# A change to a kernel

A Trainium2 kernel in Tile. Each change is traced through the code before it is run; then its result is given, and at the end why.

## The inputs

From the reference program:

~~~python
D_MODEL = 1024
BATCH = 1
SEQ = 2048
DEPTH = 1
CHUNK = 64
N_MIXERS = 4
EPS = 1e-6
GLA_HEADS = 4
GLA_DK = (D_MODEL // 2) // GLA_HEADS
GLA_DV = D_MODEL // GLA_HEADS
GLA_GATE_RANK = 16
GLA_TAU = 16.0
GLA_IN = 2 * GLA_HEADS * GLA_DK + 2 * GLA_HEADS * GLA_DV + GLA_GATE_RANK
POOL_WINDOWS = (2, 4, 8, 16)
POOL_GROUPS = len(POOL_WINDOWS)
POOL_GW = D_MODEL // POOL_GROUPS
SSD_DINNER = 2 * D_MODEL
SSD_HEADDIM = 64
SSD_HEADS = SSD_DINNER // SSD_HEADDIM
SSD_GROUPS = 4
SSD_HPG = SSD_HEADS // SSD_GROUPS
SSD_STATE = 128
SSD_CONV = 4
SSD_CONV_DIM = SSD_DINNER + 2 * SSD_GROUPS * SSD_STATE
SSD_IN = SSD_DINNER + SSD_CONV_DIM + SSD_HEADS
SB_HEADS = 16
SB_HEADDIM = D_MODEL // SB_HEADS
SB_QBLOCK = 128
FFN_DIM = 2816
FFN_CONV = 3
kernel_name = 'hybrid_chunk_causal_encoder'
~~~

The reference program's inputs, by name, type and shape:

~~~text
x: float32 [1, 2048, 1024]
mix_norm_w: float32 [1, 1024]
ffn_norm_w: float32 [1, 1024]
final_norm_w: float32 [1024]
gla_w_in: float32 [1, 1024, 3088]
gla_w_gate2: float32 [1, 16, 512]
gla_b_gate: float32 [1, 512]
gla_norm_w: float32 [1, 1024]
gla_w_out: float32 [1, 1024, 1024]
pool_w: float32 [0, 4, 256, 256]
pool_b: float32 [0, 4, 256]
pool_scale: float32 [0, 1024]
ssd_w_in: float32 [0, 1024, 5152]
ssd_conv_w: float32 [0, 4, 3072]
ssd_conv_b: float32 [0, 3072]
ssd_dt_bias: float32 [0, 32]
ssd_a_log: float32 [0, 32]
ssd_d: float32 [0, 32]
ssd_norm_w: float32 [0, 2048]
ssd_w_out: float32 [0, 2048, 1024]
sb_w_qkv: float32 [0, 1024, 3072]
sb_w_out: float32 [0, 1024, 1024]
ffn_w_up: float32 [1, 1024, 5632]
ffn_conv_w: float32 [1, 3, 5632]
ffn_conv_b: float32 [1, 5632]
ffn_w_down: float32 [1, 2816, 1024]
~~~

## The kernel

This version passes the check below. Lines that stand in the diff are not repeated here, as marked.

~~~python
# ... lines 1 to 3 stand in the diff
from concourse import mybir
from concourse.masks import make_identity
from concourse._compat import with_exitstack
F32 = mybir.dt.float32
F32R = mybir.dt.float32r
BF16 = mybir.dt.bfloat16
AF = mybir.ActivationFunctionType
ALU = mybir.AluOpType
P = 128
EPS = 1e-6
def f32(ap):
    return ap.bitcast(F32)
@with_exitstack
def hybrid_kernel(
    ctx: ExitStack,
    tc: tile.TileContext,
    x: bass.AP,
    mix_norm_w: bass.AP,
    ffn_norm_w: bass.AP,
    final_norm_w: bass.AP,
    w_in: bass.AP,
    w_gate2: bass.AP,
    b_gate: bass.AP,
    gla_norm_w: bass.AP,
    w_out: bass.AP,
    w_up: bass.AP,
    conv_w: bass.AP,
    conv_b: bass.AP,
    w_down: bass.AP,
    out: bass.AP,
):
    nc = tc.nc
    x = x[0]
    out = out[0]
    w_in, w_gate2, gla_norm_w, w_out = w_in[0], w_gate2[0], gla_norm_w[0], w_out[0]
    w_up, conv_w, conv_b, w_down = w_up[0], conv_w[0], conv_b[0], w_down[0]
    S, D = x.shape
    F = w_down.shape[0]
    H, DK, DV, RANK = 4, 128, 256, 16
    CH = 64
    T = 512
    NB = S // T
    NT = T // P
    KT = D // P
    NF = F // P
# ... lines 49 to 55 stand in the diff
    sp = ctx.enter_context(tc.tile_pool(name="sp", bufs=1))
    ps = ctx.enter_context(tc.tile_pool(name="ps", bufs=4, space=bass.MemoryType.PSUM))
    def mm_ps(name):
        return ps.tile([P, 512], F32, tag="mm", name=name, bufs=4)
    def aux_ps(name):
# ... lines 61 to 132 stand in the diff
            nc.vector.tensor_sub(lo, src, f32(hi))
# ... lines 134 to 158 stand in the diff
        nc.vector.tensor_scalar(var, ssq, 1.0 / n, EPS, op0=ALU.mult, op1=ALU.add)
        rstd = sp.tile([P, 1], F32, tag="rstd", name=f"rstd_{name}", bufs=4)
        nc.gpsimd.tensor_tensor(rstd, var, neghalf, op=ALU.pow)
        return rstd
    def norm_weight(w, name):
        nw = sp.tile([P, D], F32, tag="nw", name=f"nw_{name}", bufs=1)
        nc.sync.dma_start(nw, w.partition_broadcast(P))
        return nw
    def transpose_split(src, hi, lo, tt, name):
        for g in range(KT // 4):
            pt = aux_ps(f"pt_{name}_{g}")
            for j in range(4):
                kt = 4 * g + j
                nc.tensor.transpose(pt[:, j * P:(j + 1) * P], src[:, kt * P:(kt + 1) * P], ident)
# ... lines 173 to 377 stand in the diff
            t = sp.tile([P, 512], F32, tag="t2k", name=f"t_{n}", bufs=5)
            nc.scalar.activation(t, pu, AF.Identity, scale=cw[:, 2, c:c + 1], bias=cw[:, 3, c:c + 1])
            nc.gpsimd.tensor_copy(halo[:, c, :], u[:, T:T + 2])
            nc.vector.scalar_tensor_tensor(t, u[:, 0:T], cw[:, 0, c:c + 1], t, op0=ALU.mult, op1=ALU.add)
            nc.vector.scalar_tensor_tensor(t, u[:, 1:T + 1], cw[:, 1, c:c + 1], t, op0=ALU.mult, op1=ALU.add)
            if i == 0:
# ... lines 384 to 445 stand in the diff
    "ffn_w_up", "ffn_conv_w", "ffn_conv_b", "ffn_w_down",
]
_OUTS = [((1, 2048, 1024), "float32")]
def kernel(**inputs):
    import numpy as _np
    import concourse.bacc as _bacc
    import concourse.tile as _tile
    from concourse import mybir as _mybir
    from concourse.bass_utils import run_bass_kernel_spmd as _run
    nc = _bacc.Bacc("TRN2", target_bir_lowering=False, num_devices=1, dynamic_dma_scratch_size=1024)
    arrays, args = {}, []
    for name in _INS:
        a = _np.ascontiguousarray(inputs[name])
        arrays[f"in_{name}_dram"] = a
        args.append(nc.dram_tensor(f"in_{name}_dram", a.shape, _mybir.dt.from_np(a.dtype), kind="ExternalInput").ap())
    for i, (shape, dtype) in enumerate(_OUTS):
        dt = _mybir.dt.from_np(_np.dtype(dtype))
        args.append(nc.dram_tensor(f"out_{i}_dram", shape, dt, kind="ExternalOutput").ap())
    with _tile.TileContext(nc) as tc:
        hybrid_kernel(tc, *args)
    r = _run(nc, [arrays], core_ids=[0])
    got = tuple(r.results[0][f"out_{i}_dram"] for i in range(len(_OUTS)))
    return got[0]
~~~

## The check

Each version is built for the chip and then run in the instruction-level simulator with its race detector on. The run must end, and the outputs must be finite and agree with the reference within bounds. A version can fail by a data race, a semaphore race, a deadlock, NaN or inf, wrong values, a read of memory that it has not written, or a refusal by the build. The simulator fills memory that was never written with NaN and refuses most reads of bytes that still belong to an earlier tile. Tile gives a tile its slot at its first write; tiles of one tag take their slots in the order in which the code first writes them, while other ready work may be reordered; a deadlock over slots is found when the kernel is built.

## Change 1, to the kernel above

~~~diff
--- before.py
+++ after.py
@@ -1,3 +1,5 @@
+import heapq
+import itertools
 from contextlib import ExitStack
 import concourse.bass as bass
 import concourse.tile as tile
@@ -49,7 +51,15 @@
     NCH = T // CH
     QSCALE = float(DK) ** -0.5
     ITAU = 1.0 / 16.0
-    GRP = 4
+    GRP = 2
+    WB = 24
+    AB = 8
+    RB = 3
+    PACE = 1.8
+    WX = 1
+    DLY = 4.0
+    NLY = 5.5
+    TB1 = 8.0
     cst = ctx.enter_context(tc.tile_pool(name="cst", bufs=1))
     hp = ctx.enter_context(tc.tile_pool(name="hp", bufs=1))
     wp = ctx.enter_context(tc.tile_pool(name="wp", bufs=1))
@@ -61,72 +71,73 @@
         return ps.tile([P, 512], F32, tag="aux", name=name, bufs=4)
     ident = cst.tile([P, P], F32, name="ident")
     make_identity(nc, ident)
-    later_f = sp.tile([P, 512], F32, tag="t2k", name="later_f", bufs=5)
-    nc.gpsimd.memset(later_f[:, :P], 1.0)
-    nc.gpsimd.affine_select(
-        out=later_f[:, :P], in_=later_f[:, :P], compare_op=ALU.is_gt, fill=0.0,
-        base=0, pattern=[[-1, P]], channel_multiplier=1,
-    )
-    nc.gpsimd.memset(later_f[CH:P, 0:CH], 0.0)
-    later = cst.tile([P, P], F32R, name="later")
-    nc.vector.tensor_copy(later, later_f[:, :P])
-    IW = 2 * NCH - 2
-    ind_f = sp.tile([P, 512], F32, tag="t2k", name="ind_f", bufs=5)
-    nc.gpsimd.memset(ind_f[:, :IW], 0.0)
-    nc.gpsimd.memset(ind_f[0:CH, NCH - 2:NCH - 1], 1.0)
-    nc.gpsimd.memset(ind_f[CH:P, NCH - 1:NCH], 1.0)
-    inchunk = cst.tile([P, IW], F32R, name="inchunk")
-    nc.vector.tensor_copy(inchunk, ind_f[:, :IW])
     neghalf = cst.tile([P, 1], F32, name="neghalf")
     nc.gpsimd.memset(neghalf, -0.5)
-    w2raw = sp.tile([P, 512], F32, tag="t2k", name="w2raw", bufs=5)
-    for i in range(6):
-        nc.sync.dma_start(w2raw[i * RANK:(i + 1) * RANK, :], w_gate2)
-    for i in range(2):
-        nc.sync.dma_start(w2raw[96 + i:97 + i, :], b_gate)
-    w2s = cst.tile([P, 512], F32R, name="w2s")
-    nc.vector.tensor_copy(w2s[0:98, :], w2raw[0:98, :])
-    nc.vector.tensor_sub(w2s[64:96, :], w2raw[64:96, :], f32(w2s[64:96, :]))
-    nc.vector.tensor_sub(w2s[96:98, :], w2raw[96:98, :], f32(w2s[96:98, :]))
-    nc.vector.tensor_copy(w2s[96:97, :], w2raw[96:97, :])
-    GC = 2 * H * DK + 2 * H * DV
-    wgraw = cst.tile([P, KT, RANK], F32, name="wgraw")
-    nc.sync.dma_start(wgraw, w_in[:, GC:GC + RANK].rearrange("(kt p) c -> p kt c", p=P))
-    wghl = cst.tile([P, KT, 96], F32R, name="wghl")
-    wgh0 = cst.tile([P, KT, 96], F32R, name="wgh0")
-    nc.gpsimd.memset(f32(wgh0), 0.0)
-    for i in range(3):
-        nc.vector.tensor_copy(wghl[:, :, 32 * i:32 * i + 16], wgraw)
-        nc.vector.tensor_copy(wgh0[:, :, 32 * i:32 * i + 16], wgraw)
-        nc.vector.tensor_sub(
-            wghl[:, :, 32 * i + 16:32 * i + 32], wgraw, f32(wghl[:, :, 32 * i:32 * i + 16])
+    later = cst.tile([P, P], F32R, name="later")
+    IW = 2 * NCH - 2
+    inchunk = cst.tile([P, IW], F32R, name="inchunk")
+    def masks():
+        later_f = sp.tile([P, 512], F32, tag="t2k", name="later_f", bufs=5)
+        nc.gpsimd.memset(later_f[:, :P], 1.0)
+        nc.gpsimd.affine_select(
+            out=later_f[:, :P], in_=later_f[:, :P], compare_op=ALU.is_gt, fill=0.0,
+            base=0, pattern=[[-1, P]], channel_multiplier=1,
         )
+        nc.gpsimd.memset(later_f[CH:P, 0:CH], 0.0)
+        nc.vector.tensor_copy(later, later_f[:, :P])
+        ind_f = sp.tile([P, 512], F32, tag="t2k", name="ind_f", bufs=5)
+        nc.gpsimd.memset(ind_f[:, :IW], 0.0)
+        nc.gpsimd.memset(ind_f[0:CH, NCH - 2:NCH - 1], 1.0)
+        nc.gpsimd.memset(ind_f[CH:P, NCH - 1:NCH], 1.0)
+        nc.vector.tensor_copy(inchunk, ind_f[:, :IW])
     cw = cst.tile([P, 4, 2 * NF], F32, name="cw")
     nwT = cst.tile([P, KT], F32, name="nwT")
-    rows = sp.tile([P, 512], F32, tag="t2k", name="rows", bufs=5)
-    for k in range(3):
-        nc.sync.dma_start(rows[:2 * NF, k * P:(k + 1) * P], conv_w[k].rearrange("(f p) -> f p", p=P))
-    nc.sync.dma_start(rows[:2 * NF, 3 * P:4 * P], conv_b.rearrange("(f p) -> f p", p=P))
-    rows2 = sp.tile([P, 512], F32, tag="t2k", name="rows2", bufs=5)
-    nc.sync.dma_start(rows2[:KT, :P], gla_norm_w.rearrange("(f p) -> f p", p=P))
-    pt = aux_ps("pt_c")
-    for k in range(4):
-        nc.tensor.transpose(pt[:, k * 2 * NF:(k + 1) * 2 * NF], rows[:2 * NF, k * P:(k + 1) * P], ident[:2 * NF, :2 * NF])
-    nc.vector.tensor_copy(cw.rearrange("p a b -> p (a b)"), pt[:, :8 * NF])
-    pt = aux_ps("pt_n")
-    nc.tensor.transpose(pt[:, :KT], rows2[:KT, :P], ident[:KT, :KT])
-    nc.vector.tensor_copy(nwT, pt[:, :KT])
+    def vectors():
+        rows = sp.tile([P, 512], F32, tag="t2k", name="rows", bufs=5)
+        for k in range(3):
+            nc.sync.dma_start(rows[:2 * NF, k * P:(k + 1) * P], conv_w[k].rearrange("(f p) -> f p", p=P))
+        nc.sync.dma_start(rows[:2 * NF, 3 * P:4 * P], conv_b.rearrange("(f p) -> f p", p=P))
+        rows2 = sp.tile([P, 512], F32, tag="t2k", name="rows2", bufs=5)
+        nc.sync.dma_start(rows2[:KT, :P], gla_norm_w.rearrange("(f p) -> f p", p=P))
+        pt = aux_ps("pt_c")
+        for k in range(4):
+            nc.tensor.transpose(pt[:, k * 2 * NF:(k + 1) * 2 * NF], rows[:2 * NF, k * P:(k + 1) * P], ident[:2 * NF, :2 * NF])
+        nc.vector.tensor_copy(cw.rearrange("p a b -> p (a b)"), pt[:, :8 * NF])
+        pt = aux_ps("pt_n")
+        nc.tensor.transpose(pt[:, :KT], rows2[:KT, :P], ident[:KT, :KT])
+        nc.vector.tensor_copy(nwT, pt[:, :KT])
+    w2s = cst.tile([P, 512], F32R, name="w2s")
+    wghl = cst.tile([P, KT, 96], F32R, name="wghl")
+    def gate_weights():
+        w2raw = sp.tile([P, 512], F32, tag="t2k", name="w2raw", bufs=5)
+        for i in range(6):
+            nc.sync.dma_start(w2raw[i * RANK:(i + 1) * RANK, :], w_gate2)
+        for i in range(2):
+            nc.sync.dma_start(w2raw[96 + i:97 + i, :], b_gate)
+        nc.vector.tensor_copy(w2s[0:98, :], w2raw[0:98, :])
+        nc.vector.tensor_sub(w2s[64:96, :], w2raw[64:96, :], f32(w2s[64:96, :]))
+        nc.vector.tensor_sub(w2s[96:98, :], w2raw[96:98, :], f32(w2s[96:98, :]))
+        nc.vector.tensor_copy(w2s[96:97, :], w2raw[96:97, :])
+        GC = 2 * H * DK + 2 * H * DV
+        wgraw = cst.tile([P, KT, RANK], F32, name="wgraw")
+        nc.sync.dma_start(wgraw, w_in[:, GC:GC + RANK].rearrange("(kt p) c -> p kt c", p=P))
+        for i in range(3):
+            nc.vector.tensor_copy(wghl[:, :, 32 * i:32 * i + 16], wgraw)
+            nc.vector.tensor_sub(
+                wghl[:, :, 32 * i + 16:32 * i + 32], wgraw, f32(wghl[:, :, 32 * i:32 * i + 16])
+            )
     state = [cst.tile([P, DV], F32, name=f"state{h}") for h in range(H)]
-    for h in range(H):
-        nc.gpsimd.memset(state[h], 0.0)
     halo = cst.tile([P, 2 * NF, 2], F32, name="halo")
-    nc.gpsimd.memset(halo, 0.0)
     gstk = cst.tile([P, T], F32R, name="gstk")
-    nc.gpsimd.memset(f32(gstk[96:98, :]), 1.0)
     qhi = cst.tile([P, NT, 3 * CH], F32R, name="qhi")
     qlo = cst.tile([P, NT, 3 * CH], F32R, name="qlo")
-    nc.gpsimd.memset(f32(qhi[:, :, CH:2 * CH]), 0.0)
-    nc.gpsimd.memset(f32(qlo[:, :, CH:2 * CH]), 0.0)
+    def fills():
+        for h in range(H):
+            nc.gpsimd.memset(state[h], 0.0)
+        nc.gpsimd.memset(halo, 0.0)
+        nc.gpsimd.memset(f32(gstk[96:98, :]), 1.0)
+        nc.gpsimd.memset(f32(qhi[:, :, CH:2 * CH]), 0.0)
+        nc.gpsimd.memset(f32(qlo[:, :, CH:2 * CH]), 0.0)
     def split(hi, lo, src, scale=None):
         if scale is None:
             nc.scalar.copy(hi, src)
@@ -134,25 +145,58 @@
         else:
             nc.scalar.activation(hi, src, AF.Copy, scale=scale)
             nc.vector.scalar_tensor_tensor(lo, src, scale, f32(hi), op0=ALU.mult, op1=ALU.subtract)
-    def load_split(src, shape, name, scales=None):
-        raw = wp.tile([P, 1024], F32, tag="raw", name=f"raw_{name}", bufs=3)
-        n, m = shape
-        rv = raw[:, :n * m].rearrange("p (a b) -> p a b", b=m)
-        nc.sync.dma_start(rv, src)
-        step = max(1, 512 // m)
-        if n == 1:
-            step = 1
-        pieces = []
-        for i in range(0, n, step):
-            w = step * m
-            hi = wp.tile([P, 512], F32R, tag="w", name=f"wh_{name}_{i}", bufs=26)
-            lo = wp.tile([P, 512], F32R, tag="w", name=f"wl_{name}_{i}", bufs=26)
-            split(hi[:, :w], lo[:, :w], raw[:, i * m:i * m + w], None if scales is None else scales[i])
-            for j in range(step):
-                pieces.append((hi[:, j * m:(j + 1) * m], lo[:, j * m:(j + 1) * m]))
-        return pieces
-    def rstd_of(src, n, name):
-        junk = sp.tile([P, 1024], BF16, tag="junk", name=f"junk_{name}", bufs=1)
+    class Weights:
+        def __init__(self):
+            self.specs, self.raws, self.out = [], {}, {}
+            self.emitted, self.loaded, self.freed, self.credit = 0, 0, 0, 0.0
+            self.first, self.count = {}, {}
+        def add(self, key, loads):
+            self.first[key] = 2 * len(self.specs)
+            self.count[key] = 2 * len(loads)
+            for i, (ds, scales) in enumerate(loads):
+                self.specs.append((f"{key}_{i}", ds, scales))
+        def load(self):
+            if self.loaded < len(self.specs):
+                n, ds, _ = self.specs[self.loaded]
+                raw = wp.tile([P, 2, 512], F32, tag="raw", name=f"raw_{n}", bufs=RB)
+                for view, src in ds:
+                    nc.sync.dma_start(view(raw), src)
+                self.raws[self.loaded] = raw
+                self.loaded += 1
+        def emit(self):
+            i = self.emitted
+            n, _, scales = self.specs[i // 2]
+            while self.loaded <= i // 2:
+                self.load()
+            raw = self.raws[i // 2]
+            hi = wp.tile([P, 512], F32R, tag="w", name=f"wh_{n}_{i % 2}", bufs=WB)
+            lo = wp.tile([P, 512], F32R, tag="w", name=f"wl_{n}_{i % 2}", bufs=WB)
+            split(hi, lo, raw[:, i % 2, :], None if scales is None else scales[i % 2])
+            self.out[i] = (hi, lo)
+            self.emitted += 1
+            if i % 2 == 1:
+                del self.raws[i // 2]
+                while self.loaded < self.emitted // 2 + RB:
+                    if self.loaded >= len(self.specs):
+                        break
+                    self.load()
+        def get(self, key, j=None):
+            f, n = self.first[key], self.count[key]
+            j = n - 1 if j is None else j
+            while self.emitted <= f + j:
+                self.emit()
+            return self.out[f + j]
+        def free(self, n=1):
+            self.freed += n
+        def pace(self, us):
+            self.credit = min(self.credit + us / PACE, 1.5)
+            while self.credit >= 1 and self.emitted < 2 * len(self.specs) and 2 * (self.emitted - self.freed) + 2 + WX <= WB:
+                self.credit -= 1
+                self.emit()
+    W = Weights()
+    def rstd_of(src, n, name, junk=None):
+        if junk is None:
+            junk = sp.tile([P, 1024], BF16, tag="t2k", name=f"junk_{name}", bufs=5)
         ssq = sp.tile([P, 1], F32, tag="ssq", name=f"ssq_{name}", bufs=4)
         nc.scalar.activation(junk[:, :n], src, AF.Square, accum_out=ssq)
         var = sp.tile([P, 1], F32, tag="var", name=f"var_{name}", bufs=4)
@@ -173,205 +217,242 @@
             pv = pt.rearrange("p (a b) -> p a b", b=P)
             sl = (slice(None), slice(4 * g, 4 * g + 4), slice(tt * P, (tt + 1) * P))
             split(hi[sl], lo[sl], pv)
-    def mm3(ps_ap, pairs):
-        n = len(pairs)
+        ready.add(name)
+    seq = itertools.count()
+    clock = {"now": 0.0, "busy": False}
+    delayed = []
+    def later_do(us, fn):
+        heapq.heappush(delayed, (clock["now"] + us, next(seq), fn))
+        if us <= 0:
+            adv(0)
+    def adv(us):
+        clock["now"] += us
+        if clock["busy"]:
+            return
+        clock["busy"] = True
+        W.pace(us)
+        while delayed and delayed[0][0] <= clock["now"]:
+            heapq.heappop(delayed)[-1]()
+        clock["busy"] = False
+    ready = set()
+    def need(*what):
+        while not ready.issuperset(what):
+            heapq.heappop(delayed)[-1]()
+    def mm3(ps_ap, n, pairs, used=None):
         for i, ((ah, al), (bh, bl)) in enumerate(pairs):
             nc.tensor.matmul(ps_ap, ah, bl, start=(i == 0), stop=False)
             nc.tensor.matmul(ps_ap, al, bh, start=False, stop=False)
             nc.tensor.matmul(ps_ap, ah, bh, start=False, stop=(i == n - 1))
-    delayed = []
-    def later_do(n, fn):
-        delayed.append([n, fn])
-    def tick():
-        for d in delayed:
-            d[0] -= 1
-        while delayed and delayed[0][0] <= 0:
-            delayed.pop(0)[1]()
-    def flush():
-        while delayed:
-            delayed.pop(0)[1]()
-    def phase_a(b):
-        hT = (
-            hp.tile([P, KT, T], F32R, tag="hTh", name=f"hTh_{b}"),
-            hp.tile([P, KT, T], F32R, tag="hTl", name=f"hTl_{b}"),
-        )
-        nw = norm_weight(mix_norm_w, f"mix{b}")
-        for tt in range(NT):
-            xt = sp.tile([P, D], F32, tag="x", name=f"x_{b}_{tt}", bufs=2)
-            nc.sync.dma_start(xt, x[b * T + tt * P:b * T + (tt + 1) * P, :])
-            rstd = rstd_of(xt, D, f"a{b}_{tt}")
-            nc.vector.scalar_tensor_tensor(xt, xt, rstd, nw, op0=ALU.mult, op1=ALU.mult)
-            transpose_split(xt, hT[0], hT[1], tt, f"a{b}_{tt}")
-        return hT
-    def phase_b(b, hT):
+            if used is not None:
+                used(i)
+            adv(3 * 0.216 * ps_ap.free_size() / 512)
+    def big(name):
+        return hp.tile([P, KT, T], F32R, tag="big", name=name, bufs=4)
+    def load_x(b, tt, tag="x"):
+        xt = sp.tile([P, D], F32, tag=tag, name=f"{tag}_{b}_{tt}", bufs=2 if tag == "x" else NT)
+        nc.sync.dma_start(xt, x[b * T + tt * P:b * T + (tt + 1) * P, :])
+        return xt
+    def phase_a(b, tt, hT, nw, xt, h, us):
+        rstd = rstd_of(xt, D, f"a{b}_{tt}", h if h is not xt else None)
+        nc.vector.scalar_tensor_tensor(h, xt, rstd, nw, op0=ALU.mult, op1=ALU.mult)
+        later_do(us, lambda: transpose_split(h, hT[0], hT[1], tt, f"a{b}_{tt}"))
+    gate = {}
+    def phase_b1(b, hT):
+        need(*(f"a{b}_{tt}" for tt in range(NT)))
         pg = mm_ps(f"pg_{b}")
         for kt in range(KT):
             nc.tensor.matmul(pg[:96, :], wghl[:, kt, :], hT[0][:, kt, :], start=(kt == 0), stop=False)
-            nc.tensor.matmul(pg[:96, :], wgh0[:, kt, :], hT[1][:, kt, :], start=False, stop=(kt == KT - 1))
+            nc.tensor.matmul(pg[:96, :], wghl[:, kt, :], hT[1][:, kt, :], start=False, stop=(kt == KT - 1))
         nc.scalar.copy(gstk[0:96, :], pg[0:96, :])
         nc.vector.tensor_sub(gstk[32:64, :], pg[32:64, :], f32(gstk[32:64, :]))
-        pge = aux_ps(f"pge_{b}")
-        E = sp.tile([P, NT, H * DK], F32, tag="E", name=f"E_{b}")
+    def phase_b2(b, t0, t1, t2):
+        dec = sp.tile([P, H, NCH], F32, tag="dec", name=f"dec_{b}")
+        E2 = [sp.tile([P, 2, H * DK], F32, tag="x", name=f"E_{b}_{i}", bufs=2) for i in range(NT // 2)]
+        E = [E2[tt // 2][:, tt % 2, :] for tt in range(NT)]
+        es, pzs, L, pges = [], [], [], []
+        def softplus():
+            for tt in range(NT):
+                pz = aux_ps(f"pz_{b}_{tt}")
+                nc.tensor.matmul(pz, gstk[0:98, tt * P:(tt + 1) * P], w2s[0:98, :], start=True, stop=True)
+                e = sp.tile([P, 512], F32, tag="t2k", name=f"e_{b}_{tt}", bufs=5)
+                nc.scalar.activation(e, pz, AF.Abs)
+                nc.scalar.activation(e, e, AF.Exp, scale=-1.0)
+                es.append(e)
+                pzs.append(pz)
+            for tt in range(NT):
+                nc.scalar.activation(es[tt], es[tt], AF.Ln, bias=1.0)
+                nc.vector.scalar_tensor_tensor(es[tt], pzs[tt], 0.0, es[tt], op0=ALU.min, op1=ALU.subtract)
+            for tt in range(2):
+                halves(tt)
+        def halves(tt):
+            lh = hp.tile([P, T], F32R, tag="oa", name=f"lh_{b}_{tt}", bufs=AB)
+            ll = hp.tile([P, T], F32R, tag="oa", name=f"ll_{b}_{tt}", bufs=AB)
+            split(lh, ll, es[tt])
+            L.append((lh, ll))
+        def sums(tt):
+            if tt + 2 < NT:
+                halves(tt + 2)
+            pd = mm_ps(f"pd_{b}_{tt}")
+            for i in range(2):
+                nc.tensor.matmul(pd, later, L[tt][1 - i], start=(i == 0), stop=(i == 1))
+            if tt == 0:
+                pges.append(aux_ps(f"pge_{b}"))
+            ind = inchunk[:, NCH - 2 - 2 * tt:2 * NCH - 2 - 2 * tt]
+            for i in range(2):
+                nc.tensor.matmul(pges[0][:NCH, :], ind, L[tt][1 - i], start=(tt == 0 and i == 0), stop=(tt == NT - 1 and i == 1))
+            nc.scalar.activation(E[tt], pd, AF.Exp, scale=ITAU)
+        def ends():
+            dc = sp.tile([P, 512], F32, tag="t2k", name=f"dc_{b}", bufs=5)
+            nc.scalar.activation(dc[:NCH, :], pges[0][:NCH, :], AF.Exp, scale=ITAU)
+            later_do(1.5, lambda: decs(dc))
+        def decs(dc):
+            pt = aux_ps(f"pdec_{b}")
+            for h in range(H):
+                nc.tensor.transpose(pt[:, h * NCH:(h + 1) * NCH], dc[:NCH, h * DK:(h + 1) * DK], ident[:NCH, :NCH])
+            nc.vector.tensor_copy(dec.rearrange("p a b -> p (a b)"), pt[:, :H * NCH])
+            for r in gate["raw"]:
+                nc.scalar.activation(r, r, AF.Silu)
+            gate["open"] = True
+            ready.add(f"gates{b}")
+        later_do(t0, softplus)
         for tt in range(NT):
-            pz = mm_ps(f"pz_{b}_{tt}")
-            nc.tensor.matmul(pz, gstk[0:98, tt * P:(tt + 1) * P], w2s[0:98, :], start=True, stop=True)
-            e = sp.tile([P, 512], F32, tag="t2k", name=f"e_{b}_{tt}", bufs=5)
-            nc.scalar.activation(e, pz, AF.Abs)
-            nc.scalar.activation(e, e, AF.Exp, scale=-1.0)
-            nc.scalar.activation(e, e, AF.Ln, bias=1.0)
-            nc.vector.scalar_tensor_tensor(e, pz, 0.0, e, op0=ALU.min, op1=ALU.subtract)
-            lh = sp.tile([P, 512], F32R, tag="t2k", name=f"lh_{b}_{tt}", bufs=5)
-            ll = sp.tile([P, 512], F32R, tag="t2k", name=f"ll_{b}_{tt}", bufs=5)
-            split(lh, ll, e)
-            pd = mm_ps(f"pd_{b}_{tt}")
-            nc.tensor.matmul(pd, later, ll, start=True, stop=False)
-            nc.tensor.matmul(pd, later, lh, start=False, stop=True)
-            ind = inchunk[:, NCH - 2 - 2 * tt:2 * NCH - 2 - 2 * tt]
-            nc.tensor.matmul(pge[:NCH, :], ind, ll, start=(tt == 0), stop=False)
-            nc.tensor.matmul(pge[:NCH, :], ind, lh, start=False, stop=(tt == NT - 1))
-            nc.scalar.activation(E[:, tt, :], pd, AF.Exp, scale=ITAU)
-        dc = sp.tile([P, 512], F32, tag="t2k", name=f"dc_{b}", bufs=5)
-        nc.scalar.activation(dc[:NCH, :], pge[:NCH, :], AF.Exp, scale=ITAU)
-        pt = aux_ps(f"pdec_{b}")
-        for h in range(H):
-            nc.tensor.transpose(pt[:, h * NCH:(h + 1) * NCH], dc[:NCH, h * DK:(h + 1) * DK], ident[:NCH, :NCH])
-        dec = sp.tile([P, H, NCH], F32, tag="dec", name=f"dec_{b}")
-        nc.vector.tensor_copy(dec.rearrange("p a b -> p (a b)"), pt[:, :H * NCH])
+            later_do(t0 + t1 + t2 * tt, lambda tt=tt: sums(tt))
+        later_do(t0 + t1 + t2 * NT, ends)
         return E, dec
     wv = w_in.rearrange("(kt p) c -> p kt c", p=P)
     OQ, OK_, OV, OR = 0, H * DK, 2 * H * DK, 2 * H * DK + H * DV
-    def prep_r(b, h):
+    wov = w_out.rearrange("(vt p) c -> p vt c", p=P)
+    wuv = w_up.rearrange("(kt p) c -> p kt c", p=P)
+    def part(a, b, w):
+        return lambda raw: raw[:, :, a:b] if w is None else raw.rearrange("p a b -> p (a b)").rearrange("p (a b) -> p a b", b=w)[:, a:b, :]
+    def add_r(b, h):
         c = OR + h * DV
-        out_ = []
-        for g in range(2):
-            out_ += load_split(wv[:, 4 * g:4 * g + 4, c:c + DV], (4, DV), f"r{b}_{h}_{g}")
-        return out_
-    def prep_q(b, h):
-        c = OQ + h * DK
-        return load_split(wv[:, :, c:c + DK], (KT, DK), f"q{b}_{h}")
-    def prep_kv(b, h):
-        ck, cv = OK_ + h * DK, OV + h * DV
-        out_ = []
-        W = DK + DV
-        for g in range(KT // 2):
-            raw = wp.tile([P, 1024], F32, tag="raw", name=f"raw_kv{b}_{h}_{g}", bufs=3)
-            rv = raw[:, :2 * W].rearrange("p (a b) -> p a b", b=W)
-            nc.sync.dma_start(rv[:, :, 0:DK], wv[:, 2 * g:2 * g + 2, ck:ck + DK])
-            nc.sync.dma_start(rv[:, :, DK:W], wv[:, 2 * g:2 * g + 2, cv:cv + DV])
-            for j in range(2):
-                hi = wp.tile([P, 512], F32R, tag="w", name=f"wh_kv{b}_{h}_{g}_{j}", bufs=26)
-                lo = wp.tile([P, 512], F32R, tag="w", name=f"wl_kv{b}_{h}_{g}_{j}", bufs=26)
-                split(hi[:, :W], lo[:, :W], rv[:, j, :])
-                out_.append((hi[:, :W], lo[:, :W]))
-        return out_
-    def prep_wo(b, dh):
-        out_ = []
-        for g in range(KT // 2):
-            out_ += load_split(
-                w_out.rearrange("(vt p) c -> p vt c", p=P)[:, 2 * g:2 * g + 2, dh * 512:(dh + 1) * 512],
-                (2, 512), f"wo{b}_{dh}_{g}", scales=[nwT[:, 2 * g + j:2 * g + j + 1] for j in range(2)],
-            )
-        return out_
-    def comp_r(b, h, hT, w, rs):
-        for tt in range(NT):
-            pr = mm_ps(f"pr_{b}_{h}_{tt}")
-            mm3(pr[:, :DV], [((hT[0][:, kt, tt * P:(tt + 1) * P], hT[1][:, kt, tt * P:(tt + 1) * P]), w[kt]) for kt in range(KT)])
-            r = sp.tile([P, DV], F32, tag="rs", name=f"rs_{b}_{h}_{tt}", bufs=4)
+        W.add(f"r{b}_{h}", [([(part(0, 4, DV), wv[:, 4 * g:4 * g + 4, c:c + DV])], None) for g in range(KT // 4)])
+    def add_qkv(b, h):
+        cols = ((OQ + h * DK, 0, DK), (OK_ + h * DK, DK, 2 * DK), (OV + h * DV, 2 * DK, 2 * DK + DV))
+        W.add(f"q{b}_{h}", [
+            ([(part(o, e, None), wv[:, 2 * g:2 * g + 2, c:c + e - o]) for c, o, e in cols], None) for g in range(KT // 2)
+        ])
+    def add_o(b, dh):
+        W.add(f"o{b}_{dh}", [
+            (
+                [(part(0, 512, None), wov[:, 2 * g:2 * g + 2, dh * 512:(dh + 1) * 512])],
+                [nwT[:, 2 * g + j:2 * g + j + 1] for j in range(2)],
+            ) for g in range(KT // 2)
+        ])
+    def add_u(b, f):
+        W.add(f"u{b}_{f}", [([(part(0, KT, P), wuv[:, :, c * P:(c + 1) * P])], None) for c in (f, NF + f)])
+    def add_d(b, f):
+        W.add(f"d{b}_{f}", [([(part(0, 512, None), w_down[f * P:(f + 1) * P, :].rearrange("p (a c) -> p a c", a=2))], None)])
+    def w_r(b, h, kt):
+        hi, lo = W.get(f"r{b}_{h}", kt // 2)
+        o = (kt % 2) * DV
+        return hi[:, o:o + DV], lo[:, o:o + DV]
+    def w_q(b, h, kt, a, e):
+        hi, lo = W.get(f"q{b}_{h}", kt)
+        return hi[:, a:e], lo[:, a:e]
+    def w_u(b, f, i, kt):
+        hi, lo = W.get(f"u{b}_{f}", 2 * i + kt // 4)
+        o = (kt % 4) * P
+        return hi[:, o:o + P], lo[:, o:o + P]
+    def hs(hT, kt, sl):
+        return hT[0][:, kt, sl], hT[1][:, kt, sl]
+    def comp_r_tile(b, h, hT, tt, rs):
+        pr = mm_ps(f"pr_{b}_{h}_{tt}")
+        ts = slice(tt * P, (tt + 1) * P)
+        mm3(pr[:, :DV], KT, ((hs(hT, kt, ts), w_r(b, h, kt)) for kt in range(KT)), lambda i: W.free() if tt == NT - 1 and i % 2 == 1 else None)
+        r = sp.tile([P, DV], F32, tag="rs", name=f"rs_{b}_{h}_{tt}", bufs=4)
+        if not gate["open"]:
+            nc.scalar.copy(r, pr[:, :DV])
+            gate["raw"].append(r)
+        else:
             nc.scalar.activation(r, pr[:, :DV], AF.Silu)
-            rs.append(r)
-            tick()
-    def comp_q(b, h, hT, w):
+        rs.append(r)
+    def comp_q(b, h, hT):
         pq = mm_ps(f"pq_{b}_{h}")
-        mm3(pq, [(w[kt], (hT[0][:, kt, :], hT[1][:, kt, :])) for kt in range(KT)])
+        mm3(pq, KT, ((w_q(b, h, kt, 0, DK), hs(hT, kt, slice(0, T))) for kt in range(KT)))
         pv = pq.rearrange("p (a c s) -> p a c s", c=2, s=CH)
         for c in range(2):
             sl = (slice(None), slice(None), slice(2 * c * CH, (2 * c + 1) * CH))
             nc.scalar.activation(qhi[sl], pv[:, :, c, :], AF.Copy, scale=QSCALE)
             nc.vector.scalar_tensor_tensor(qlo[sl], pv[:, :, c, :], QSCALE, f32(qhi[sl]), op0=ALU.mult, op1=ALU.subtract)
-        tick()
-    def comp_kv(b, h, hT, w, E, dec, rs, oT):
+    def comp_kv(b, h, hT, E, dec, rs, oT):
         for tt in range(NT):
             n = f"{b}_{h}_{tt}"
             pp = mm_ps(f"pkv_{n}")
-            W = DK + DV
-            mm3(pp[:, :W], [((hT[0][:, kt, tt * P:(tt + 1) * P], hT[1][:, kt, tt * P:(tt + 1) * P]), w[kt]) for kt in range(KT)])
+            ts = slice(tt * P, (tt + 1) * P)
+            N = DK + DV
+            mm3(pp[:, :N], KT, ((hs(hT, kt, ts), w_q(b, h, kt, DK, 512)) for kt in range(KT)), lambda i, tt=tt: W.free() if tt == NT - 1 else None)
             kd = sp.tile([P, DK], F32, tag="kd", name=f"kd_{n}", bufs=2)
-            nc.vector.tensor_mul(kd, pp[:, :DK], E[:, tt, h * DK:(h + 1) * DK])
+            nc.vector.tensor_mul(kd, pp[:, :DK], E[tt][:, h * DK:(h + 1) * DK])
             kh = sp.tile([P, DK], F32R, tag="kh", name=f"kh_{n}", bufs=2)
             kl = sp.tile([P, DK], F32R, tag="kl", name=f"kl_{n}", bufs=2)
             split(kh, kl, kd)
             vh = sp.tile([P, DV], F32R, tag="vh", name=f"vh_{n}", bufs=2)
             vl = sp.tile([P, DV], F32R, tag="vl", name=f"vl_{n}", bufs=2)
-            split(vh, vl, pp[:, DK:W])
-            later_do(1, lambda tt=tt, n=n, kh=kh, kl=kl, vh=vh, vl=vl: scan_k(b, h, tt, n, kh, kl, vh, vl, dec, rs, oT))
-            tick()
+            split(vh, vl, pp[:, DK:N])
+            later_do(DLY, lambda tt=tt, n=n, kh=kh, kl=kl, vh=vh, vl=vl: scan_k(b, h, tt, n, kh, kl, vh, vl, dec, rs, oT))
     def scan_k(b, h, tt, n, kh, kl, vh, vl, dec, rs, oT):
         S_ = []
         for c in range(2):
             pk = aux_ps(f"pk_{n}_{c}")
             r = slice(c * CH, (c + 1) * CH)
-            mm3(pk[:, :DV], [((kh[r, :], kl[r, :]), (vh[r, :], vl[r, :]))])
+            mm3(pk[:, :DV], 1, [((kh[r, :], kl[r, :]), (vh[r, :], vl[r, :]))])
             ci = 2 * tt + c
             nc.vector.scalar_tensor_tensor(state[h], state[h], dec[:, h, ci:ci + 1], pk[:, :DV], op0=ALU.mult, op1=ALU.add)
             sh = sp.tile([P, DV], F32R, tag="sh", name=f"sh_{n}_{c}", bufs=3)
             sl = sp.tile([P, DV], F32R, tag="sl", name=f"sl_{n}_{c}", bufs=3)
             split(sh, sl, state[h])
             S_.append((sh, sl))
-        later_do(1, lambda: scan_o(b, h, tt, n, S_, rs, oT))
+        later_do(DLY, lambda: scan_o(b, h, tt, n, S_, rs, oT))
     def scan_o(b, h, tt, n, S_, rs, oT):
         po = aux_ps(f"po_{n}")
         pairs = [((qhi[:, tt, c * CH:c * CH + P], qlo[:, tt, c * CH:c * CH + P]), S_[c]) for c in range(2)]
-        mm3(po[:, :DV], pairs)
-        rstd = rstd_of(po[:, :DV], DV, f"o{n}")
+        mm3(po[:, :DV], 2, pairs)
         og = sp.tile([P, DV], F32, tag="og", name=f"og_{n}", bufs=2)
+        rstd = rstd_of(po[:, :DV], DV, f"o{n}", og)
         nc.vector.scalar_tensor_tensor(og, po[:, :DV], rstd, rs[tt], op0=ALU.mult, op1=ALU.mult)
-        later_do(1, lambda: scan_x(b, h, tt, n, og, oT))
+        later_do(DLY, lambda: scan_x(b, h, tt, n, og, oT))
     def scan_x(b, h, tt, n, og, oT):
         pt = aux_ps(f"px_{n}")
         for j in range(2):
             nc.tensor.transpose(pt[:, j * P:(j + 1) * P], og[:, j * P:(j + 1) * P], ident)
-        for j in range(2):
-            sl = (slice(None), slice(tt * P, (tt + 1) * P))
-            hi, lo = oT[2 * h + j]
-            split(hi[sl], lo[sl], pt[:, j * P:(j + 1) * P])
-    def phase_d(b, oT, wo):
-        h2T = (
-            hp.tile([P, KT, T], F32R, tag="hTh", name=f"h2Th_{b}"),
-            hp.tile([P, KT, T], F32R, tag="hTl", name=f"h2Tl_{b}"),
-        )
+        sl = (slice(None), slice(2 * h, 2 * h + 2), slice(tt * P, (tt + 1) * P))
+        split(oT[0][sl], oT[1][sl], pt[:, :DV].rearrange("p (a b) -> p a b", b=P))
+        ready.add(f"x{n}")
+    def phase_d(b, oT):
+        h2T = (big(f"h2Th_{b}"), big(f"h2Tl_{b}"))
         nw = norm_weight(ffn_norm_w, f"ffn{b}")
         x1 = []
         for dh in range(2):
-            w = wo(dh)
             for tt in range(NT):
                 n = f"{b}_{dh}_{tt}"
                 if dh == 0:
-                    xt = sp.tile([P, D], F32, tag="x1", name=f"x1_{b}_{tt}", bufs=NT)
-                    nc.sync.dma_start(xt, x[b * T + tt * P:b * T + (tt + 1) * P, :])
-                    x1.append(xt)
+                    x1.append(load_x(b, tt, "x1") if b > 0 else x0[tt])
                 py = mm_ps(f"py_{n}")
-                mm3(py, [((oT[vt][0][:, tt * P:(tt + 1) * P], oT[vt][1][:, tt * P:(tt + 1) * P]), w[vt]) for vt in range(KT)])
+                need(*(f"x{b}_{h}_{tt}" for h in range(H)))
+                ts = slice(tt * P, (tt + 1) * P)
+                mm3(py, KT, (((oT[0][:, vt, ts], oT[1][:, vt, ts]), W.get(f"o{b}_{dh}", vt)) for vt in range(KT)), lambda i, tt=tt: W.free() if tt == NT - 1 else None)
                 sl = slice(dh * 512, (dh + 1) * 512)
                 nc.vector.tensor_add(x1[tt][:, sl], x1[tt][:, sl], py)
                 if dh == 1:
-                    rstd = rstd_of(x1[tt], D, f"d{b}_{tt}")
                     h2 = sp.tile([P, D], F32, tag="x", name=f"h2_{b}_{tt}", bufs=2)
+                    rstd = rstd_of(x1[tt], D, f"d{b}_{tt}", h2)
                     nc.vector.scalar_tensor_tensor(h2, x1[tt], rstd, nw, op0=ALU.mult, op1=ALU.mult)
-                    later_do(1, lambda tt=tt, h2=h2: transpose_split(h2, h2T[0], h2T[1], tt, f"d{b}_{tt}"))
-                tick()
-        flush()
+                    later_do(NLY, lambda tt=tt, h2=h2: transpose_split(h2, h2T[0], h2T[1], tt, f"d{b}_{tt}"))
         return x1, h2T
-    wuv = w_up.rearrange("(kt p) c -> p kt c", p=P)
-    def prep_u(b, f):
-        return [load_split(wuv[:, :, c * P:(c + 1) * P], (KT, P), f"u{b}_{c}") for c in (f, NF + f)]
-    def prep_d(b, f):
-        return load_split(w_down[f * P:(f + 1) * P, :].rearrange("p (a c) -> p a c", a=2), (2, 512), f"d{b}_{f}")
-    def comp_u(b, f, h2T, w):
+    def comp_u(b, f, h2T, parts=1):
         cv = []
+        pus = [mm_ps(f"pu_{b}_{c}") for c in (f, NF + f)]
+        n = T // parts
+        for p in range(parts):
+            need(*(f"d{b}_{tt}" for tt in range(p * NT // parts, (p + 1) * NT // parts)))
+            for i in range(2):
+                ts = slice(p * n, (p + 1) * n)
+                mm3(pus[i][:, ts], KT, ((w_u(b, f, i, kt), hs(h2T, kt, ts)) for kt in range(KT)), lambda j, p=p: W.free() if p == parts - 1 and j % 4 == 3 else None)
         for i, c in enumerate((f, NF + f)):
             n = f"{b}_{c}"
-            pu = mm_ps(f"pu_{n}")
-            mm3(pu, [(w[i][kt], (h2T[0][:, kt, :], h2T[1][:, kt, :])) for kt in range(KT)])
+            pu = pus[i]
             u = sp.tile([P, T + 2], F32, tag="u", name=f"u_{n}", bufs=2)
             nc.gpsimd.tensor_copy(u[:, 0:2], halo[:, c, :])
             nc.scalar.copy(u[:, 2:T + 2], pu)
@@ -384,62 +465,95 @@
                 nc.scalar.activation(t, t, AF.Silu)
             cv.append(t)
         nc.vector.tensor_mul(cv[0], cv[0], cv[1])
-        ah = hp.tile([P, T], F32R, tag="oa", name=f"ah_{b}_{f}", bufs=16)
-        al = hp.tile([P, T], F32R, tag="oa", name=f"al_{b}_{f}", bufs=16)
+        ah = hp.tile([P, T], F32R, tag="oa", name=f"ah_{b}_{f}", bufs=AB)
+        al = hp.tile([P, T], F32R, tag="oa", name=f"al_{b}_{f}", bufs=AB)
         split(ah, al, cv[0])
-        tick()
         return ah, al
-    def comp_d(b, fs, aT, w, x1):
-        for dh in range(2):
-            for tt in range(NT):
-                py = aux_ps(f"pd_{b}_{fs[0]}_{dh}_{tt}")
-                mm3(py, [((aT[f][0][:, tt * P:(tt + 1) * P], aT[f][1][:, tt * P:(tt + 1) * P]), w[f][dh]) for f in fs])
+    def comp_d(b, fs, aT, x1, bank=aux_ps):
+        for tt in range(NT):
+            for dh in range(2):
+                py = bank(f"pd_{b}_{fs[0]}_{dh}_{tt}")
+                ts = slice(tt * P, (tt + 1) * P)
+                mm3(py, len(fs), (((aT[f][0][:, ts], aT[f][1][:, ts]), W.get(f"d{b}_{f}", dh)) for f in fs), lambda i, tt=tt: W.free() if tt == NT - 1 else None)
                 sl = slice(dh * 512, (dh + 1) * 512)
                 nc.vector.tensor_add(x1[tt][:, sl], x1[tt][:, sl], py)
-                tick()
-    def final(b, x1):
+    def final_tile(b, tt, x1, nw):
+        rstd = rstd_of(x1[tt], D, f"f{b}_{tt}")
+        nc.vector.scalar_tensor_tensor(x1[tt], x1[tt], rstd, nw, op0=ALU.mult, op1=ALU.mult)
+        nc.scalar.dma_start(out[b * T + tt * P:b * T + (tt + 1) * P, :], x1[tt])
+    groups = [list(range(i, min(i + GRP, NF))) for i in range(0, NF, GRP)]
+    for b in range(NB):
+        for h in range(H):
+            add_r(b, h)
+            add_qkv(b, h)
+        for dh in range(2):
+            add_o(b, dh)
+        add_u(b, 0)
+        for g, fs in enumerate(groups):
+            for f in fs:
+                if f + 1 < NF:
+                    add_u(b, f + 1)
+                if f == fs[0] and g > 0:
+                    for d in groups[g - 1]:
+                        add_d(b, d)
+        for d in groups[-1]:
+            add_d(b, d)
+    x0 = [load_x(0, 0, "x1")]
+    nw = norm_weight(mix_norm_w, "mix0")
+    for tt in range(1, NT):
+        x0.append(load_x(0, tt, "x1"))
+        W.load()
+    gate.update(open=False, raw=[])
+    hT = (big("hTh_0"), big("hTl_0"))
+    rs = []
+    for tt in range(NT):
+        if tt == 1:
+            gate_weights()
+            masks()
+            fills()
+        h = sp.tile([P, D], F32, tag="x", name=f"h_0_{tt}", bufs=2)
+        phase_a(0, tt, hT, nw, x0[tt], h, 0)
+        if tt > 0:
+            comp_r_tile(0, 0, hT, tt - 1, rs)
+    vectors()
+    phase_b1(0, hT)
+    E, dec = phase_b2(0, 2.0, TB1, 2.5)
+    for b in range(NB):
+        oT = (big(f"oTh_{b}"), big(f"oTl_{b}"))
+        for h in range(H):
+            if h > 0:
+                rs = []
+            for tt in range(len(rs), NT):
+                comp_r_tile(b, h, hT, tt, rs)
+            comp_q(b, h, hT)
+            need(f"gates{b}")
+            comp_kv(b, h, hT, E, dec, rs, oT)
+        x1, h2T = phase_d(b, oT)
+        pend = None
+        for g, fs in enumerate(groups):
+            aT = {}
+            for f in fs:
+                aT[f] = comp_u(b, f, h2T, 2 if f == 0 else 1)
+                if b + 1 < NB and NF - 6 <= f < NF - 2:
+                    tt = f - (NF - 6)
+                    if tt == 0:
+                        hT = (big(f"hTh_{b + 1}"), big(f"hTl_{b + 1}"))
+                        nw = norm_weight(mix_norm_w, f"mix{b + 1}")
+                    xt = load_x(b + 1, tt)
+                    phase_a(b + 1, tt, hT, nw, xt, xt, 4.0)
+                if f == fs[0] and pend is not None:
+                    comp_d(b, *pend, x1)
+            pend = (fs, aT)
+        if b + 1 < NB:
+            gate.update(open=False, raw=[])
+            phase_b1(b + 1, hT)
+            rs = []
+            comp_r_tile(b + 1, 0, hT, 0, rs)
+            E, dec = phase_b2(b + 1, 0, TB1, 2.5)
+        comp_d(b, *pend, x1, mm_ps)
         nw = norm_weight(final_norm_w, f"fin{b}")
         for tt in range(NT):
-            rstd = rstd_of(x1[tt], D, f"f{b}_{tt}")
-            nc.vector.scalar_tensor_tensor(x1[tt], x1[tt], rstd, nw, op0=ALU.mult, op1=ALU.mult)
-            nc.scalar.dma_start(out[b * T + tt * P:b * T + (tt + 1) * P, :], x1[tt])
-    groups = [list(range(i, min(i + GRP, NF))) for i in range(0, NF, GRP)]
-    hT = phase_a(0)
-    for b in range(NB):
-        E, dec = phase_b(b, hT)
-        oT = [
-            (
-                hp.tile([P, T], F32R, tag="oa", name=f"oTh_{b}_{v}", bufs=16),
-                hp.tile([P, T], F32R, tag="oa", name=f"oTl_{b}_{v}", bufs=16),
-            )
-            for v in range(KT)
-        ]
-        for h in range(H):
-            rs = []
-            wr = prep_r(b, h)
-            wq = prep_q(b, h)
-            comp_r(b, h, hT, wr, rs)
-            wk = prep_kv(b, h)
-            comp_q(b, h, hT, wq)
-            comp_kv(b, h, hT, wk, E, dec, rs, oT)
-        flush()
-        x1, h2T = phase_d(b, oT, lambda dh: prep_wo(b, dh))
-        pend = None
-        wus = {0: prep_u(b, 0)}
-        for g, fs in enumerate(groups):
-            aT, wd = {}, {}
-            for f in fs:
-                if f + 1 < NF:
-                    wus[f + 1] = prep_u(b, f + 1)
-                aT[f] = comp_u(b, f, h2T, wus.pop(f))
-                if f == fs[0] and pend is not None:
-                    comp_d(b, *pend, x1)
-                wd[f] = prep_d(b, f)
-            pend = (fs, aT, wd)
-        if b + 1 < NB:
-            hT = phase_a(b + 1)
-        comp_d(b, *pend, x1)
-        final(b, x1)
+            later_do((20.0 + 4.0 * tt) if b + 1 < NB else 0, lambda b=b, tt=tt, x1=x1, nw=nw: final_tile(b, tt, x1, nw))
 _INS = [
     "x", "mix_norm_w", "ffn_norm_w", "final_norm_w",
     "gla_w_in", "gla_w_gate2", "gla_b_gate", "gla_norm_w", "gla_w_out",
~~~

### Trace

1. Hunks in order.
 - Imports `heapq` and `itertools`; constants `GRP=2`, `WB=24`, `AB=8`, `RB=3` and delays.
 - Setup is moved into `masks`, `vectors`, `gate_weights`, `fills`; `wgh0` is gone.
 - `load_split` becomes class `Weights` (tags `raw`, `w`); `junk` moves to `t2k`.
 - A heap keyed by a Python clock replaces `tick`/`flush`, with `need` and `ready`.
 - Tag `big` (4) holds hT, oT and h2T; `E` moves to tag `x`; `lh`/`ll` move to `oa` (8).
 - Silu of early `rs` is deferred to `decs`; `comp_u` may split its columns; `comp_d` may use `mm`; final tiles are delayed.

2. Does it fit SBUF? Bytes per partition:
 - cst: 512+4+512+56+704+32+2048+3072+512+4096+352+2048+3072+3072 = 20092.
 - hp: 4×16384+8×2048 = 81920. wp: 3×4096+24×2048 = 61440.
 - sp: t2k 10240, x 8192, x1 16384, nw 4096, rs 4096, kd/kh/kl 3072, vh/vl 4096, sh/sl 6144, og 2048, u about 4160, small ones about 512; 63040.
 - Total about 226492. The passing version adds `wgh0` 3072, two w slots 4096, E 8192 and junk 2048, and has 16384 more in oa but 32768 less in big; hence 227516. Against 229376 less the 1024 scratch, 228352, the new sum is smaller and fits. PSUM stays 4+4 banks.

3. Are moved constants written before they are read? `fills`, `masks` and `gate_weights` run at `tt == 1`, before `phase_b1`. `nwT` is read by o0 splits. Before `vectors()`, pacing needs `2 * (emitted - freed) + 3 <= 24`, so at most 11 pieces are emitted: r0_0 (4) and part of q0_0 (8). Specs for o0 come much later. `cw` and `halo` are first read in `comp_u`. All ordered.

4. Is the gate product still right without `wgh0`? Columns 32i..+15 hold the high weight, +16..+31 the low. With both hT halves each row block gives wh·(hh+hl) and wl·(hh+hl); the stacked `w2s` sums them. This adds only the wl·hl term. All 96 columns are written.

5. Weight pieces against consumers. r: two specs, four pieces, piece `kt // 2` holding two 256-wide kt. q: four specs, piece kt = [q128|k128|v256]. u: pieces `2 * i + kt // 4`. d: piece dh. o: piece vt, scaled by `nwT[2g+j]`. Frees: r 4, q 8 at tt=3, o 8, u 4 (`j % 4 == 3`, two per i), d 2 per f. They equal the counts, so `freed` never drifts.

6. Can the w ring close on itself? Forced emission at `comp_d` for group 1: u3 (4 pieces) precedes d0,d1 (4), 8 pieces, 16 tiles. At the block end: d20,d21 (4), r (4), paced up to 11, 22 tiles. q after r: 8 live. Never above 12 pieces. `raw`: the next load follows both splits of the consumed raw, so three slots suffice.

7. Does clock ordering break data order? `qhi` has one buffer. The last kv tile ends at t; `scan_o(3)` comes near t+9.5. The next head's `comp_r` takes 4×2.59 = 10.4 and `comp_q` 5.2 before it writes qhi, so not before about t+15.5. The read is traced first. State order: `scan_k` entries are at least 3.9 apart. Under `need`, `busy` is False, so a popped `scan_k` could nest another callback during its 0.32 step; another `scan_k` is never that close, and a nested `scan_o` or `scan_x` touches neither `state` nor an open bank.

8. `sh` has three slots. `scan_k(0)` runs at 4.37, `scan_o(0)` is due at 9.02, but `scan_k(1)` is due at 7.89 and runs at 7.94. So sh_1_1, a fourth tile, is traced before the reader that releases sh_0_0. A cycle? `scan_o(0)` needs qhi, sh_0_0, sh_0_1 and an aux bank; none depends on sh_1_1. `scan_k(2)`, whose state update waits on sh_1_1's split, is due at 12.4, after `scan_o(0)`. Ready work may pass, so the slot frees.

9. `oa` has eight. At block end ah/al 20,21 hold 4, `softplus` (immediate, `t0=0`) takes lh/ll 0,1, total 8. `sums(0)` is due at 8.0, inside the 10.4 of `comp_d`; it first writes lh_2. Its matmuls on L[0], traced after, do not read lh_2 and free two slots. Also acyclic. Middle groups peak at 6 tiles.

10. Other tags.
 - `t2k`: e_0..e_3 plus one for junk or dc; five.
 - aux: four pz, all released by the stt; afterwards pge holds one, leaving three.
 - `x`: both E tiles are last read in kv of h=3, before h2 is written; xt tiles of the next block are transposed (`need`) before E is rewritten.
 - `big`: hT+oT, then oT+h2T, then h2T+next hT; at most four.
 - `nw`: fin{b} is last used about 32 us on; ffn{b+1} comes at phase_d, much later.

11. PSUM groups. `comp_u` with parts=2 closes columns 0:256 before start=True on 256:512 of the same bank; the Trainium skill's PSUM page says such a start clears bits, not data. `pge` starts once and stops at tt=3 i=1, alone in its bank. Two open groups never share a bank.

12. Deferred Silu: `decs` applies it to every raw `r`, then opens the gate; `need(f"gates{b}")` stands before `comp_kv`, so `scan_o` reads gated values. Block 0 residual: `h` is separate from `x0[tt]`, so x1 starts from unmodified x. `og` and `h` serve as scratch for Square and are then overwritten; these overlapping writes of one tile are ordered by Tile.

13. Are all callbacks run? `phase_b1` needs a{b}_tt, phase_d needs x{b}_h_tt, `comp_u` needs d{b}_tt; each name is pushed earlier, and the last final tiles use delay 0 with `adv(0)`. The earlier ones fall due in the next block. Operand legality: GpSimd touches only SBUF. `free_size()` on a tile is not settled by the printed lines.

14. Weighing: no certain fault is found. The riskiest access is the fourth `sh` tile (and lh_2 in `oa`) written ahead of its slot's release; it closes because `scan_o(0)` precedes `scan_k(2)` and reads nothing of the blocked tile. The forecast is a pass, with slot deadlock the leading residual.

Verdict before the run: it passes the check (chance of passing: 80 in 100).

### Result

The version passed the check.

## Why change 1 passed

A near version read memory that it had not written, or went out of bounds:

~~~text
RuntimeError: Attempt to read data for sbuf tensor h2Tl_0_2313 (id: 420) accessed memory that's potentially conflicting with
  - hTh_0_109 (line 248, id: 30)
~~~

From that version to this one:

~~~diff
--- before.py
+++ after.py
@@ -218,4 +218,5 @@
             sl = (slice(None), slice(4 * g, 4 * g + 4), slice(tt * P, (tt + 1) * P))
             split(hi[sl], lo[sl], pv)
+        ready.add(name)
     seq = itertools.count()
     clock = {"now": 0.0, "busy": False}
@@ -234,6 +235,7 @@
             heapq.heappop(delayed)[-1]()
         clock["busy"] = False
-    def flush():
-        while delayed:
+    ready = set()
+    def need(*what):
+        while not ready.issuperset(what):
             heapq.heappop(delayed)[-1]()
     def mm3(ps_ap, n, pairs, used=None):
@@ -257,4 +259,5 @@
     gate = {}
     def phase_b1(b, hT):
+        need(*(f"a{b}_{tt}" for tt in range(NT)))
         pg = mm_ps(f"pg_{b}")
         for kt in range(KT):
@@ -311,4 +314,5 @@
                 nc.scalar.activation(r, r, AF.Silu)
             gate["open"] = True
+            ready.add(f"gates{b}")
         later_do(t0, softplus)
         for tt in range(NT):
@@ -416,4 +420,5 @@
         sl = (slice(None), slice(2 * h, 2 * h + 2), slice(tt * P, (tt + 1) * P))
         split(oT[0][sl], oT[1][sl], pt[:, :DV].rearrange("p (a b) -> p a b", b=P))
+        ready.add(f"x{n}")
     def phase_d(b, oT):
         h2T = (big(f"h2Th_{b}"), big(f"h2Tl_{b}"))
@@ -426,4 +431,5 @@
                     x1.append(load_x(b, tt, "x1") if b > 0 else x0[tt])
                 py = mm_ps(f"py_{n}")
+                need(*(f"x{b}_{h}_{tt}" for h in range(H)))
                 ts = slice(tt * P, (tt + 1) * P)
                 mm3(py, KT, (((oT[0][:, vt, ts], oT[1][:, vt, ts]), W.get(f"o{b}_{dh}", vt)) for vt in range(KT)), lambda i, tt=tt: W.free() if tt == NT - 1 else None)
@@ -441,4 +447,5 @@
         n = T // parts
         for p in range(parts):
+            need(*(f"d{b}_{tt}" for tt in range(p * NT // parts, (p + 1) * NT // parts)))
             for i in range(2):
                 ts = slice(p * n, (p + 1) * n)
@@ -520,6 +527,5 @@
                 comp_r_tile(b, h, hT, tt, rs)
             comp_q(b, h, hT)
-            while not gate["open"]:
-                heapq.heappop(delayed)[-1]()
+            need(f"gates{b}")
             comp_kv(b, h, hT, E, dec, rs, oT)
         x1, h2T = phase_d(b, oT)
~~~

The weakest place is where `comp_u` takes over `h2T`. `phase_d` no longer flushes; each `transpose_split` is queued at `NLY = 5.5`. The one for tt=3 is queued when the last `mm3` ends. In `comp_u(b, 0, h2T, 2)` the first half is 16 steps of 0.324, so the Python clock has gained 5.18 when the half covering columns 256:512 starts. That is less than 5.5: the writer of columns 384:512 is not yet traced, and Tile can order a read only after writers already traced.

In this version `need(*(f"d{b}_{tt}" for tt in range(p * NT // parts, (p + 1) * NT // parts)))` pops the queue until d0_2 and d0_3 stand in `ready`, filled by `ready.add(name)` after the splits.

The near version lacks those lines. Its message names a read of `h2Tl_0` over memory still held by `hTh_0`. Both tiles share tag `big`, and the first matmul of a product, `nc.tensor.matmul(ps_ap, ah, bl, ...)`, reads the low half, which fits. The message gives the tile but not the columns, so tt=3 as the missing part is likely.

The deciding rule comes from the code (trace order and the clock) together with the check's refusal to read an earlier tile's bytes.

On a chip. No chip run of this version is shown, and a pass in the simulator leaves that open.

The trace in hindsight. The forecast was right. Step 13 decided it, naming `comp_u` needs d{b}_tt, though without timing how close the read comes. Step 8 is false at "is due at 12.4": `scan_k(1)` adds 0.648, so tile 2 ends at 9.07; `scan_o(0)` runs inside that last step and brings the clock to 9.72, so `scan_k(2)` is due at 13.72. The order it concludes, `scan_o(0)` first, stands. The result settles the open `free_size()` doubt in step 13 and the `sh` and `oa` slot doubts of steps 8 and 9 for the build.

To carry over. When a flush is replaced by work released on a trace-time clock, compare each writer's delay with the clock time before its first reader, and find the line that forces the writer to be traced when the delay is longer.
